# A change to a kernel

A Trainium2 kernel in Tile. Each change is traced through the code before it is run; then its result is given, and at the end why.

## The inputs

From the reference program:

~~~python
D_MODEL = 1024
BATCH = 1
SEQ = 512
DEPTH = 1
D_MIX = D_MODEL
HEAD_DIM = 64
D_ATTN = D_MIX // 2
N_HEADS = D_ATTN // HEAD_DIM
D_CONV = D_MIX - D_ATTN
D_IN = 3 * D_ATTN + 2 * D_CONV
CONV_WIDTH = 31
DILATED_BRANCHES = ((128, 1), (512, 4), (2048, 16))
ATTN_BLOCK = 128
N_GROUPS = 4
EXPERTS_PER_GROUP = 8
N_EXPERTS = N_GROUPS * EXPERTS_PER_GROUP
TOP_K_INNER = 2
D_EXPERT = D_MODEL // 2
MOE_BLOCK = 256
NORM_EPS = 1e-6
N_MOD = 6
CHUNK = 64
Q_BLOCK = 128
N_META = 16
SB_HEADS = 8
SB_HEAD_DIM = 64
GLA_HEADS = 4
GLA_HEAD_DK = 128
GLA_HEAD_DV = 256
GATE_RANK = 16
GATE_TAU = 16.0
D_FF = 2816
CONV_W = 3
N_BRANCHES = 2
EPS = 1e-6
SB_WIDTH = SB_HEADS * SB_HEAD_DIM
GLA_K_WIDTH = GLA_HEADS * GLA_HEAD_DK
GLA_V_WIDTH = GLA_HEADS * GLA_HEAD_DV
IN_WIDTHS = (SB_WIDTH, SB_WIDTH, SB_WIDTH, GLA_K_WIDTH, GLA_K_WIDTH, GLA_V_WIDTH, GLA_V_WIDTH, GATE_RANK, N_BRANCHES * D_MODEL)
_drawn_inputs = setup_inputs
def setup_inputs(seed=0):
    out = dict(first_inputs(seed))
    for name, value in second_inputs(seed + 1).items():
        if name != "x":
            out[name + "_2"] = value
    return out
def setup_inputs(seed=0):
    import zlib
    import numpy as np
    out = dict(_drawn_inputs(seed))
    spreads = {}
    factors = {'b_mod': 2.709,
     'g_norm1': 5.246,
     'conv_b': 8.0,
     'conv_ln_g': 7.401,
     'conv_ln_b': 7.242,
     'g_norm2': 3.135,
     'b_router_group': 8.0,
     'b_router_expert': 7.546,
     'gla_head_norm_2': 4.907,
     'norm_mix_post_2': 3.483,
     'norm_ffn_pre_2': 3.2,
     'conv_b_2': 5.098,
     'norm_ffn_post_2': 4.93}
    for name, (base, spread) in spreads.items():
        noise = np.random.default_rng([zlib.crc32(name.encode()), seed]).standard_normal(out[name].shape)
        drawn = base * np.exp(spread * noise) if base else spread * noise
        out[name] = __import__('jax').numpy.asarray(drawn.astype(out[name].dtype))
    for name, factor in factors.items():
        out[name] = (out[name] * factor).astype(out[name].dtype)
    return out
~~~

## The kernel

This version passes the check below. Parts that the changes do not touch are left out, as marked.

~~~python
import math
from contextlib import ExitStack
import numpy as np
import concourse.bass as bass
import concourse.tile as tile
import concourse.bacc as bacc
from concourse import mybir
from concourse.bass_utils import run_bass_kernel_spmd
F32 = mybir.dt.float32
F32R = mybir.dt.float32r
I32 = mybir.dt.int32
AF = mybir.ActivationFunctionType
OP = mybir.AluOpType
# ... lines 14 to 16 left out
P = 128
T = 512
D = 1024
KD = D // P
# ... lines 21 to 24 left out
NE = 32
DE = 512
COLS = [
    ("b_mod", 48), ("g_norm1", 8), ("w_router", 8 * 36), ("conv_b", 4), ("conv_ln_g", 4), ("conv_ln_b", 4),
    ("conv_w", 4 * 31), ("g_norm2", 8), ("c", 8),
    ("g_final", 8), ("norm_mix_pre", 8), ("b_gk", 4), ("gla_head_norm", 2),
# ... lines 31 to 37 left out
NCOL1 = COFF["g_final"][0]
# ... lines 39 to 41 left out
def pack_inputs(a):
    f = lambda n: np.asarray(a[n])
    parts = {
# ... lines 45 to 47 left out
        "g_norm2": col(f("g_norm2")), "g_final": col(f("g_final")),
# ... lines 49 to 68 left out
    R = lambda a0, n: range(a0, a0 + n * P, P)
# ... lines 70 to 128 left out
def block2_constants():
# ... lines 130 to 138 left out
    rst = np.ones((P, L), np.float32)
# ... lines 140 to 146 left out
    live = [[t, dt, g] for g, t, dt in gens]
# ... lines 148 to 161 left out
def build(nc, tc, I, out, dbg=None):
    with ExitStack() as ctx:
        _build(ctx, nc, tc, I, out, dbg or {})
def _build(ctx, nc, tc, I, out, dbg):
    mm = nc.tensor.matmul
    transpose = nc.tensor.transpose
    act = nc.scalar.activation
    tt = nc.vector.tensor_tensor
# ... lines 170 to 174 left out
    def flat(t):
        return t.rearrange("p a b -> p (a b)")
# ... lines 177 to 179 left out
    const = ctx.enter_context(tc.tile_pool(name="const", bufs=1))
    X = ExitStack()
    xp = X.enter_context(tc.tile_pool(name="X", bufs=1, side="right"))
# ... lines 183 to 218 left out
                t = ring[0].tile([P, 2048], F32, name="raw", tag="raw", bufs=ring[1])
# ... lines 220 to 264 left out
        mm(ps, lh, rh, start=first, stop=False)
        mm(ps, lh, rl, start=False, stop=False)
        mm(ps, ll, rh, start=False, stop=last)
    H2 = ExitStack()
    h2p = H2.enter_context(tc.tile_pool(name="H2", bufs=1, side="right"))
    A = ExitStack()
    big = A.enter_context(tc.tile_pool(name="A", bufs=1, side="right"))
# ... lines 272 to 274 left out
    def cc(name, i=0, n=1):
        o = COFF[name][0] + i
        return cpk1[:, o:o + n] if o < NCOL1 else cpk2[:, o - NCOL1:o - NCOL1 + n]
    xt2 = [xp.tile([P, 4, L], F32, name=f"x{h}") for h in range(2)]
    hT = [t[:, i, :] for t in xt2 for i in range(4)]
    xT = [t[:, NM:] for t in hT]
    ident = const.tile([P, P], F32, name="ident")
    ones = const.tile([P, P], F32, name="ones")
    nc.vector.memset(ones, 1.0)
# ... lines 284 to 297 left out
    NOV = 2 * T // (CAP + 1)
    raw0 = ctx.enter_context(tc.tile_pool(name="raw0", bufs=2))
    raw1 = ctx.enter_context(tc.tile_pool(name="raw1", bufs=2))
# ... lines 301 to 312 left out
    castp = A.enter_context(tc.tile_pool(name="cast", bufs=1, side="right"))
    A1 = ExitStack()
    early = A1.enter_context(tc.tile_pool(name="A1", bufs=1))
    PA = ExitStack()
    pp = PA.enter_context(tc.tile_pool(name="psumA", bufs=1, space=PSUM))
# ... lines 318 to 322 left out
    for h in range(2):
        mm(pc[:, h, :], ones[0:1, :], c1[:, h * 512:(h + 1) * 512], start=True, stop=True)
    act(crow_h2, flat(pc), AF.Silu)
    ccol = early.tile([P, KD], F32, name="ccol")
    tc.keep_in_program_order(act(ccol, cc("c", 0, KD), AF.Silu))
    ccols = early.tile([P, KD, 32], F32, name="ccols")
    for k in range(KD):
        nc.gpsimd.tensor_scalar(ccols[:, k, :], ones[:, 0:32], ccol[:, k:k + 1], None, OP.mult)
# ... lines 331 to 384 left out
    for before, p in zip([None, *items], [*items, None]):
# ... lines 386 to 417 left out
    nc.gpsimd.tensor_tensor(gfp, cc("g_final", 0, 8), cc("norm_mix_pre", 0, 8), OP.mult)
# ... lines 419 to 423 left out
    def mod_gen():
        crow = crow_h2
        for n, (j, h) in enumerate(mod_order):
# ... lines 427 to 443 left out
            if n == 20:
                crow = flat(u)[:, :D]
# ... lines 446 to 448 left out
            pinned(n < 2, tt(modc[:, c:c + 2], macc[:, c:c + 2], cc("b_mod", c, 2), OP.add))
# ... lines 450 to 454 left out
    def mod_columns():
        for ps, ev, c in rows_of:
# ... lines 457 to 460 left out
            tt(modc[:, c:c + 2], ps[:, 256:260:2], cc("b_mod", c, 2), OP.add)
# ... lines 462 to 464 left out
    for k in range(KD):
# ... lines 466 to 471 left out
        mm(pss[g, :], ones[:, 0:32], sq, start=(k < 4), stop=(k >= 4), skip_group_check=True)
    with tc.high_priority(offset=100):
        ev = big.tile([P, T], F32, name="ev", tag="sq", bufs=2)
        act(ev, pss, AF.Copy)
        mm(pst, ones, ev, start=True, stop=True)
# ... lines 477 to 486 left out
    def normed1(k0):
        next(mod)
        next(mod)
        stt(a1[:, k0:k0 + 2], modc[:, 8 + k0:10 + k0], 1.0, cc("g_norm1", k0, 2), OP.add, OP.mult)
# ... lines 491 to 542 left out
    def conv_gen():
        for m in range(4):
            for j in range(31 if m < 3 else 31 - NPT):
                src = u[:, m, 2 + j:2 + j + T]
                w = cc("conv_w", m * 31 + j)
                if j == 0:
                    ts(y[:, m, :], src, w, cc("conv_b", m), OP.mult, OP.add)
# ... lines 550 to 554 left out
        with tc.high_priority(offset=-300):
# ... lines 556 to 648 left out
    wr = lambda k: cc("w_router", 36 * k, 36)
# ... lines 650 to 653 left out
    nc.gpsimd.tensor_tensor(shr, cc("w_router", 0, KD * 36).rearrange("p (k n) -> p k n", n=36),
# ... lines 655 to 658 left out
    for k in range(KD):
        mm(ps[:, :36], ones, shr[:, k, :], start=(k == 0), stop=False)
    mm(ps[:, :36], ones[0:1, :], brow, start=False, stop=True)
    act(cbc, ps[:, :36], AF.Copy)
    A1.close()
    B = ExitStack()
    raw2 = B.enter_context(tc.tile_pool(name="raw2", bufs=6))
    ws.add_pool(raw2, 6, nmoe - 4)
    a2 = const.tile([P, KD], F32, name="a2")
    stt(a2, modc[:, 32:40], 1.0, cc("g_norm2", 0, 8), OP.add, OP.mult)
# ... lines 669 to 685 left out
    def router(st):
# ... lines 687 to 690 left out
        mm(plg[0][0:64, :], cc("w_router", 36 * m, 64), xs, start=(m == 0), stop=(m == KD - 1), skip_group_check=True)
        mm(plg[1][64:128, :], ones[:, 0:64], sq, start=(m == 0), stop=(m == KD - 1), skip_group_check=True)
# ... lines 693 to 709 left out
    def conv_norm():
        ps = p1("psl")
        for m in range(4):
            mm(ps, ones, y[:, m, :], start=(m == 0), stop=(m == 3))
        yield
        with tc.high_priority(offset=PCN):
# ... lines 716 to 719 left out
        with tc.high_priority(offset=PCN):
            tc.keep_in_program_order(nc.scalar.preload_act_table_set("natural_log_exp_and_others"))
            for m in range(4):
                sq = big.tile([P, T], F32, name="sqc", tag=("sq", "t512")[m % 2], bufs=2)
                act(sq, y[:, m, :], AF.Square)
                mm(ps2, ones, sq, start=(m == 0), stop=(m == 3))
# ... lines 726 to 730 left out
        with tc.high_priority(offset=PCN):
            for m in range(4):
                tt(y[:, m, :], y[:, m, :], r, OP.mult)
                act(y[:, m, :], y[:, m, :], AF.Silu, bias=cc("conv_ln_b", m), scale=cc("conv_ln_g", m))
# ... lines 735 to 737 left out
    def pe_taps():
        ps = p1("pyt")
        for i in range(NPT):
# ... lines 741 to 743 left out
            act(dg[:, i % 2, :], ident, AF.Copy, scale=cc("conv_w", 93 + j))
            mm(ps, dg[:, i % 2, :], u[:, 3, 2 + j:2 + j + T], start=(i == 0), stop=(i == NPT - 1))
        with tc.high_priority(offset=PCN):
            tt(y[:, 3, :], ps, y[:, 3, :], OP.add)
    cn = conv_norm()
    for m in range(6):
        if m == 3:
            pe_taps()
            nc.gpsimd.tensor_copy(flat(u)[:, :D], crow_h2)
# ... lines 753 to 760 left out
    for a in range(2):
        mt = big.tile([P, T], F32, name="mt", tag="t512", bufs=2)[:, :4 * NM].rearrange("p (k t) -> p k t", t=NM)
        act(mt, xt2[a][:, :, 0:NM], AF.Square)
        for k in range(4):
            mm(pm[:, :NM], ones, mt[:, k, :], start=(a == 0 and k == 0), stop=(a == 1 and k == 3))
    act(r1m, pm[:, :NM], AF.Sqrt, bias=epsb, scale=1.0 / D)
    nc.vector.reciprocal(r1m, r1m)
    for k in range(KD):
        nc.gpsimd.tensor_tensor(mnm[:, k, :], hT[k][:, 0:NM], r1m, OP.mult)
        nc.gpsimd.tensor_scalar(mnm[:, k, :], mnm[:, k, :], cc("norm_mix_pre", k), None, OP.mult)
# ... lines 771 to 789 left out
    with tc.high_priority(offset=50):
# ... lines 791 to 799 left out
    A.close()
    raw3 = B.enter_context(tc.tile_pool(name="raw3", bufs=5))
    ws.add_pool(raw3, 5, nmoe)
    M = ExitStack()
    mp = M.enter_context(tc.tile_pool(name="M", bufs=1, side="right"))
    ep = B.enter_context(tc.tile_pool(name="E", bufs=2))
    Q = ExitStack()
    rp = Q.enter_context(tc.tile_pool(name="R", bufs=1))
    lg = rp.tile([P, 4, 36], F32, name="lg")
    tt(lg, plg[:, :, 0:36], r4.to_broadcast([P, 4, 36]), OP.mult)
    PA.close()
    PB = ExitStack()
    pp = PB.enter_context(tc.tile_pool(name="psumB", bufs=1, space=PSUM))
# ... lines 813 to 815 left out
    FB = NPR + 2
    NB = FB + NOV
    sid = mp.tile([P, 2, 4], F32, name="sid")
    tsl = mp.tile([P, NB], F32, name="tsl")
    wsl = mp.tile([P, NB], F32, name="wsl")
# ... lines 821 to 823 left out
    h2h = wide(mp, "h2h", "h2h", F32R)[1]
    h2h = [h2h[:, i] for i in range(4)]
    hs2 = [[ep.tile([P, D], F32, name="h2s", tag="x", bufs=3)] for _ in range(3)]
    hs2.append([ep.tile([P, DE], F32, name="h2s", tag=t, bufs=1) for t in ("hs", "hT")])
    for i in range(4):
        act(h2h[i], h2[i], AF.Copy, scale=r4[:, i])
# ... lines 830 to 843 left out
    def scratch(tag, n, *shape):
        t = (rp if n < DE else ep).tile([P, n], F32, name=tag, tag=tag, bufs=1)[:, :math.prod(shape)]
        names = "abcd"[:len(shape)]
        return t.rearrange(f"p ({' '.join(names)}) -> p {' '.join(names)}", **dict(zip(names[1:], shape[1:])))
# ... lines 848 to 862 left out
    eg, es = scratch("s1", 256, 4, 4, 8), sm(4, 8)
# ... lines 864 to 877 left out
    trr = ep.tile([P, 4, 256], F32R, name="trr", tag="oh", bufs=1)
    trlr, onesr = trr[:, 0, 0:P], trr[:, 0, P:2 * P]
    nc.gpsimd.tensor_copy(trlr, trl)
    nc.gpsimd.tensor_copy(onesr, ones)
    psk = pms("psk")
    mm(psk[:, :P], trlr, flat(ohs), start=True, stop=False)
    for i in range(3):
        mm(psk[:, (i + 1) * NE:P], onesr, ohs[:, i:i + 1, :].to_broadcast([P, 3 - i, NE]), start=False, stop=(i == 2))
    rk = psk[:, :P].rearrange("p (i e) -> p i e", e=NE)
    low_rows(0)
    by_tile = lambda v: v[:, None, :].to_broadcast([P, 4, NE])
    def slots_to(dst, q):
        t = scratch("s1", 256, 2, 4, NE)
        tt(t, oh, q[:, None].to_broadcast([P, 2, 4, NE]), OP.mult)
        nc.vector.reduce_sum(dst, t, axis=AX.X)
    q = sm(4, NE)
    ts(q, rk, CAP - 0.5, 8.0 * T, OP.is_ge, OP.mult)
    tt(q, q, by_tile(e64), OP.add)
    tt(q, q, rk, OP.add)
    slots_to(sid0, q)
    def slots():
        tc.keep_in_program_order(nc.vector.reduce_sum(tot, ohs.bitcast(F32).rearrange("p i e -> p e i"), axis=AX.X))
        cn = pms("pcn")[:, :NE]
        mm(cn, ones, tot, start=True, stop=True)
        key, hot, c1, c2, pos, cap, base, t, d, nb, g = [sm(NE) for _ in range(11)]
        def best(oh, k):
            mx = sm(1)
            red(mx, k, axis=AX.X, op=OP.max)
            ts(oh, k, mx, None, OP.is_equal)
        def trade(oh, place):
            at, to = sm(1), sm(1)
            tt(t, oh, pos, OP.mult)
            nc.vector.reduce_sum(at, t, axis=AX.X)
            ts(at, at, float(place), None, OP.subtract)
            ts(to, at, -1.0, None, OP.mult)
            ts(t, pos, float(place), None, OP.is_equal)
            stt(pos, t, at, pos, OP.mult, OP.add)
            stt(pos, oh, to, pos, OP.mult, OP.add)
        stt(key, cn, float(NE), cand, OP.mult, OP.add)
        best(hot, key)
        stt(key, cn, -float(NE), cand, OP.mult, OP.add)
        stt(key, hot, -1.0e5, key, OP.mult, OP.add)
        best(c1, key)
        stt(key, c1, -1.0e5, key, OP.mult, OP.add)
        best(c2, key)
        copy(pos, iota[:, :NE])
        for oh_, place in ((hot, 2 * NPR), (c1, NE - 2), (c2, NE - 1)):
            trade(oh_, place)
        ts(cap, hot, float(CAP), float(CAP), OP.mult, OP.add)
        tt(t, c1, c2, OP.add)
        stt(cap, t, -float(CAP // 2), cap, OP.mult, OP.add)
        ts(t, pos, 2 * NPR + 0.5, float(CAP), OP.is_ge, OP.mult)
        stt(base, pos, float(CAP), t, OP.mult, OP.add)
        ts(t, pos, NE - 1.5, -float(CAP // 2), OP.is_ge, OP.mult)
        tt(base, base, t, OP.add)
        tt(d, cn, cap, OP.subtract)
        nbc = scratch("hs", DE, NE, 4)
        tt(nbc, bc(d, 4), thr[:, None, :].to_broadcast([P, NE, 4]), OP.is_ge)
        nc.vector.reduce_sum(nb, nbc, axis=AX.X)
        nc.vector.tensor_tensor_scan(cs, ones[:, :NE], nb, 0.0, OP.mult, OP.add)
        tt(g, cs, nb, OP.subtract)
        ts(g, g, 128.0, float(FB * P), OP.mult, OP.add)
        tt(g, g, cap, OP.subtract)
        tt(g, g, base, OP.subtract)
        tt(q, rk, by_tile(cap), OP.is_ge)
        tt(q, q, by_tile(g), OP.mult)
        tt(q, q, by_tile(base), OP.add)
        tt(q, q, rk, OP.add)
        slots_to(sid, q)
        eo = sm(NOV + 1 + NE)
        for n, tag in enumerate(("hs", "hT")):
            at = scratch(tag, DE, NE // 2, NE)
            tt(at, iota[:, n * NE // 2:][:, :NE // 2, None].to_broadcast([P, NE // 2, NE]),
               pos[:, None, :].to_broadcast([P, NE // 2, NE]), OP.is_equal)
            tt(at, at, io(NE, NE // 2), OP.mult)
            nc.vector.reduce_sum(eo[:, NOV + 1 + n * NE // 2:][:, :NE // 2], at, axis=AX.X)
        cmp_ = scratch("hs", DE, NOV, NE)
        tt(cmp_, iota[:, 0:NOV][:, :, None].to_broadcast([P, NOV, NE]),
           cs[:, None, :].to_broadcast([P, NOV, NE]), OP.is_ge)
        nc.vector.reduce_sum(eo[:, 0:NOV], cmp_, axis=AX.X)
        ts(eo[:, 0:NOV], eo[:, 0:NOV], float(NE - 1), None, OP.min)
        copy(eo[:, NOV:NOV + 1], cs[:, NE - 1:NE])
        copy(ovf, eo)
# ... lines 961 to 967 stand in the diff
        act(ge, gd, AF.Exp)
        nc.vector.reduce_sum(pg, ge, axis=AX.X)
        nc.vector.reciprocal(pg, pg)
        tc.keep_in_program_order(tt(ex, v2, v1, OP.subtract))
        act(ex, ex, AF.Exp)
        ts(den, ex, 1.0, None, OP.add)
        nc.vector.reciprocal(den, den)
        tt(wk[0], den, pg, OP.mult)
        tt(wk[1], wk[0], ex, OP.mult)
        pstab = pms("pstab")
        for k in range(2):
            blk, pos, c = sm(4), sm(4), scratch("s1", 256, 4, NB - 1)
            tc.keep_in_program_order(stt(c, io(NB - 1), 128.0, bc(sid[:, k, :], NB - 1), OP.mult, OP.subtract))
            ts(c, c, -127.5, None, OP.is_le)
            nc.vector.reduce_sum(blk, c, axis=AX.X)
            stt(pos, blk, -128.0, sid[:, k, :], OP.mult, OP.add)
            vv = scratch(("hs", "hT")[k], DE, 4, 3, NB)
            tt(vv[:, :, 0, :], io(NB), bc(blk, NB), OP.is_equal)
            tt(vv[:, :, 1, :], vv[:, :, 0, :], bc(tok, NB), OP.mult)
            tt(vv[:, :, 2, :], vv[:, :, 0, :], bc(wk[k], NB), OP.mult)
# ... lines 988 to 994 stand in the diff
        copy(wsl, pstab[:, 2 * NB:3 * NB])
    fixed = [False]
    def fix(i):
        return tc.keep_in_program_order(i) if fixed[0] else i
    def gather(base, n, sid, banks=()):
        x = [ep.tile([P, KD, P], F32, name="x", tag="x", bufs=3) for _ in range(n)]
        return x, gather_steps(base, x, sid, list(banks))
    def slots_of(base, x, sid):
        n = len(x) * P
        oh = ep.tile([P, 4, 256], F32R, name="oh", tag="oh", bufs=1)
        if base == 0.0:
            sp = sid
        else:
            sp = ep.tile([P, 2, 4], F32, name="sp", tag="sp")
            tc.keep_in_program_order(ts(sp, sid, base, None, OP.subtract))
        for i in range(4):
            ts(oh[:, i, :n], iota[:, :n], sp[:, 0, i:i + 1], None, OP.is_equal)
            stt(oh[:, i, :n], iota[:, :n], sp[:, 1, i:i + 1], oh[:, i, :n].bitcast(F32), OP.is_equal, OP.add)
            if i % 2:
                yield oh
    def rows_out(x):
        def out(k, ps):
            for b in range(len(x)):
                act(x[b][:, k, :], ps[:, b * P:(b + 1) * P], AF.Identity, bias=sh2(k))
                ts(x[b][:, k + 1, :], ps[:, 256 + b * P:][:, :P], sh2(k + 1), None, OP.add)
        return out
    def row_products(ps, oh, n, k, parts, tiles=range(4)):
        for i in tiles:
            for w in parts:
                fix(mm(ps[k // 2][:, k % 2 * 256:][:, :n], w[i][:, k * P:(k + 1) * P], oh[:, i, :n],
                       start=(i == 0 and w is h2h and k % 2 == 0), stop=(i == 3 and w is h2l and k % 2 == 1),
                       skip_group_check=True))
    def gather_steps(base, x, sid, banks):
        n, out = len(x) * P, rows_out(x)
        for oh in slots_of(base, x, sid):
            yield
        def products(k, parts, tiles=range(4)):
            row_products(ps, oh, n, k, parts, tiles)
        late, ps = None, {}
        done = len(banks)
        if done:
            ps = {k: b("psg") for k, b in enumerate(banks)}
            for i in range(4):
                for k in range(KD):
                    products(k, [h2h], [i])
        for k in range(KD):
            if k // 2 not in ps:
                ps[k // 2] = pms("psg")
            products(k, [h2l] if done else [h2h, h2l])
            if late is not None and k % 2 == 0:
                out(late, ps[late // 2])
            late = k - 1
            yield
        out(late, ps[late // 2])
        yield
    def run(g):
        for _ in g:
            pass
    def both(ps, l, w, i, first, last):
        for b in range(2):
            s = slice(CAP * b, CAP * b + CAP)
            fix(mm(ps[s, :], l[:, s], w[:, 2 * b + i, :], start=first, stop=last, skip_group_check=True))
    def three(ps, l, ws3, i, first, last):
        for g in range(4):
            s = slice(32 * g, 32 * g + 32)
            fix(mm(ps[s, :], l[:, s], ws3[max(g - 1, 0)][:, i, :], start=first, stop=last, skip_group_check=True))
    def gate_up(x, ps, p=None):
        one = p == HOT
        for k in range(KD):
            if p == TRI:
                if k % 4 == 0:
                    w = ws.several(3, 512)
                three(ps, x[:, k, :], w, k % 4, k == 0, k == KD - 1)
                yield
                continue
            if k % (4 if one else 2) == 0:
                w = ws.nxt(512)
            if one:
                fix(mm(ps, x[:, k, :], w[:, k % 4, :], start=(k == 0), stop=(k == KD - 1)))
            else:
                both(ps, x[:, k, :], w, k % 2, k == 0, k == KD - 1)
            yield
    def hidden_T(hs):
        pt = pms("pht")
        for k in range(4):
            fix(transpose(pt[:, k * P:(k + 1) * P], hs[:, k * P:(k + 1) * P], ident))
        return pt
    def hidden(pt, t=None):
        if t is None:
            t = ep.tile([P, 4, P], F32, name="hT", tag="hT", bufs=1)
        act(flat(t), pt, AF.Copy)
        return t
    def down(t, psd, p=None):
        one = p == HOT
        for k in range(4):
# ... lines 1090 to 1096 left out
            if k % 2 == 0 or not one:
                w = ws.nxt(512)
            for n in range(2):
                if one:
                    fix(mm(psd[n], t[:, k, :], w[:, k % 2 * 2 + n, :], start=(k == 0), stop=(k == 3)))
                else:
                    both(psd[n], t[:, k, :], w, n, k == 0, k == 3)
                yield
    def weighted(psd, w, spare=False):
        yh, yl = [(ep.tile([P, D], F32R, name="yx", tag="x", bufs=3) if spare else
                   yp.tile([P, D], F32R, name=n, tag=n)) for n in ("yh", "yl")]
        for n in range(2):
            s = slice(n * 512, (n + 1) * 512)
            act(yh[:, s], psd[n], AF.Copy, scale=w)
            stt(yl[:, s], psd[n], w, yh[:, s].bitcast(F32), OP.mult, OP.subtract)
        return yh, yl
    def slots_T(t, spare=False):
        o = ep.tile([P, T], F32R, name="ohT", tag="hT", bufs=1) if spare else yp.tile([P, T], F32R, name="ohT", tag="ohT")
        tc.keep_in_program_order(ts(o, iota, t, None, OP.is_equal))
        return o
    class RowSums:
        def __init__(self, ps):
            self.pss, self.bank, self.pend = ps("pss"), ps, []
        def ready(self, m):
            if m % 2 == 0:
                if m:
                    self.add()
                self.sq = ep.tile([P, KD, P], F32, name="sq", tag="x", bufs=3).rearrange("p (a k) n -> p a (k n)", a=2)
            act(self.sq[:, m % 2, :], xT[m], AF.Square)
            self.pend.append((m, self.sq[:, m % 2, :]))
        def add(self):
            for m, sq in self.pend:
                for n, w in enumerate((ones[:, 0:32], g2r[:, m, :])):
                    g = m % 2 * 2 + n
                    mm(self.pss[32 * g:32 * g + 32, :], w, sq, start=(m < 2), stop=(m >= 6), skip_group_check=True)
            self.pend = []
        def done(self):
            ev = ep.tile([P, DE], F32, name="ev", tag="hs", bufs=1)
            act(ev, self.pss, AF.Copy)
            s12 = self.bank("ps12")[:, :8].rearrange("p (i n) -> p i n", n=2)
            for i in range(4):
                mm(s12[:, i, :], ev[:, i * P:(i + 1) * P], sel, start=True, stop=True)
            r0, r1, r2 = [rs_[:, n, 1:5] for n in range(3)]
            act(r0, s12[:, :, 0], AF.Sqrt, bias=epsb, scale=1.0 / D)
            nc.vector.reciprocal(r0, r0)
            tt(r1, r0, r0, OP.mult)
            tt(r1, r1, s12[:, :, 1], OP.mult)
            act(r1, r1, AF.Sqrt, bias=epsb, scale=1.0 / D)
            nc.vector.reciprocal(r1, r1)
            tt(r2, r0, r1, OP.mult)
    def scatter(rows, o, bank, ready=lambda m: None):
        yh, yl = rows
        def add(m, ps):
            stt(xT[m], ps, gt2(m), xT[m], OP.mult, OP.add)
            ready(m)
        late = None
        for m in range(KD):
            ps = bank("psx")
            s = slice(m * P, (m + 1) * P)
            fix(mm(ps, yh[:, s], o, start=True, stop=False))
            fix(mm(ps, yl[:, s], o, start=False, stop=True))
            if late:
                add(*late)
            late = m, ps
            yield
        add(*late)
    side, xs = [], {}
    hs = {}
    nothing = lambda: (None for _ in range(8))
    def advance():
        for g in list(side):
            if next(g, g) is g:
                side.remove(g)
    def start_gather(p, sid, banks=()):
        n = 2
        x, g = gather(float(p * P), n, sid, banks)
        xs.update({p + i: x[i] for i in range(n)})
        side.append(g)
    start_gather(0, sid0, (pms, pms, pms, pdn))
    for n in range(7):
# ... lines 1177 to 1188 stand in the diff
        xs.update({p + i: x[i] for i in range(n)})
        *_, oh = slots_of(float(p * P), x, sid)
        yield
        out = rows_out(x)
        for k0 in (0, 4):
            ps = {k // 2: pms("psg") for k in (k0, k0 + 2)}
            for k in range(k0, k0 + 4):
                row_products(ps, oh, n * P, k, [h2h, h2l])
            for k in (k0, k0 + 2):
                out(k, ps[k // 2])
            yield
    def steps(g, n):
        for _ in range(n):
            next(g)
            advance()
    def close_item(q):
        tt(hs[q], hs[q], pu[q], OP.mult)
# ... lines 1206 to 1211 stand in the diff
        if q is not None:
            close_item(q)
        if nx not in xs:
            rest = pick(nx - nx % 2)
            next(rest)
        pg[p] = pgu("pgu")
        g = gate_up(xs[p], pg[p], p)
        steps(g, 4)
        if q is not None:
            pt = hidden_T(hs.pop(q))
            t = hidden(pt)
        if rest:
            next(rest)
        steps(g, 4)
        hs[p] = ep.tile([P, DE], F32, name="hs", tag="hs", bufs=1)
        act(hs[p], pg[p], AF.Silu)
        late = nothing()
        if q is not None:
            psd = [pdn("pdn"), pdn("pdn")]
            steps(down(t, psd, q), 8)
            o = slots_T(tsl[:, q:q + 1])
            late = scatter(weighted(psd, wsl[:, q:q + 1]), o, pms)
        if rest:
            next(rest)
        pu[p] = pgu("pgu")
        g = gate_up(xs[p], pu[p], p)
        for _ in range(2):
            steps(g, 4)
            for _ in range(4):
                next(late)
        run(late)
    q = items[-1]
    close_item(q)
    t = hidden(hidden_T(hs.pop(q)))
    fixed[0] = False
    psd = [pdn("pdn"), pdn("pdn")]
    o_last = slots_T(tsl[:, q:q + 1])
    run(down(t, psd))
    last = weighted(psd, wsl[:, q:q + 1])
    n_over = nc.values_load(ovf[0:1, NOV:NOV + 1], min_val=0, max_val=NOV)
    main = ws
    with tc.For_i(0, n_over, 1) as o:
        cols = ep.tile([P, 3], F32, name="cols")
        copy(cols[:, 0:1], ovb[:, bass.ds(o, 1)])
        copy(cols[:, 1:2], tsl[:, bass.ds(o + FB, 1)])
        copy(cols[:, 2:3], wsl[:, bass.ds(o + FB, 1)])
        e = nc.sync.value_load(ovf[0:1, bass.ds(o, 1)], min_val=0, max_val=NE - 1)
        ws = Stream([(I["w_moe"][bass.ds(e, 1), i, :, :].rearrange("a p n -> (a p) n"), (2048,), False)
                     for i in range(6)])
        ws.add_pool(raw2, 6)
        (x,), g = gather(cols[:, 0:1], 1, sid)
        run(g)
        pgo = [pgu("pg"), pgu("pu")]
        for h in range(2):
            run(gate_up(x, pgo[h], HOT))
        ho = ep.tile([P, DE], F32, name="hs", tag="hs", bufs=1)
        act(ho, pgo[0], AF.Silu)
        tt(ho, ho, pgo[1], OP.mult)
        t = hidden(hidden_T(ho), ep.tile([P, KD, P], F32, name="x", tag="x", bufs=3)[:, :4])
        pdo = [pdn("pdn"), pdn("pdn")]
        run(down(t, pdo, HOT))
        run(scatter(weighted(pdo, cols[:, 2:3], True), slots_T(cols[:, 1:2], True), pms))
    ws = main
    PB.close()
    PB = ExitStack()
    pp = PB.enter_context(tc.tile_pool(name="psumB2", bufs=1, space=PSUM))
    pns, psx, pdn, pvv = pb("ns", 1), pb("sx", 2), pb("dn", 2), pb("vv", 3)
    tc.keep_in_program_order(nc.scalar.preload_act_table_set("sqrt_and_others"))
    class Halves:
        def tile(self, shape, dt, name, tag, bufs):
            if tag == "whi":
                self.t = raw1.tile([P, 2048], dt, name="wsplit", tag="raw", bufs=2)
            return self.t[:, :1024] if tag == "whi" else self.t[:, 1024:]
    ws.pool, ws.rc, ws.rings, ws.lo = Halves(), 2, ws.rings[:1], tt
    ws.rings[0][3], ws.pin = len(plan), nmoe + 1
    ws.hold_at(nmoe + 2)
    ws.load()
    ws.cast(ws.i + 2)
    uh = wide(mp, "uh", "h2h", F32R)[0]
    ult, _ = halves("ul", F32R)
# ... lines 1292 to 1297 left out
    shift = ep.tile([P, DE], F32, name="shift", tag="hT", bufs=1)[:, :256]
# ... lines 1299 to 1308 left out
        raw = []
# ... lines 1310 to 1337 left out
    def spread(r, bank):
        dg = flat(ep.tile([P, KD, P], F32, name="dg", tag="x", bufs=3))[:, :T]
# ... lines 1340 to 1342 left out
        mm(ps, ones, dg, start=True, stop=True)
# ... lines 1344 to 1371 left out
    B.close()
    HP = ctx.enter_context(tc.tile_pool(name="H", bufs=1))
# ... lines 1374 to 1383 left out
    def psum_pool(name, n1, n2):
        st = ExitStack()
        pool = st.enter_context(tc.tile_pool(name=name, bufs=1, space=PSUM))
# ... lines 1387 to 1415 left out
    E = ((O5, NM + T // 2), (NM + T // 2, L))
    def part(ap, a):
        return ap[:, E[a][0]:E[a][1]]
    class Sums:
# ... lines 1420 to 1424 left out
        def flush(self, a, last=True):
            for sq in self.pend[a]:
                mm(self.ps[a], ones, part(sq, a), start=(self.n[a] == 0), stop=last)
# ... lines 1428 to 1445 left out
    for k in range(KD):
        stt(xT[k], xT[k], cc("g_final", k), rsf, OP.mult, OP.mult)
    dr = ctx.enter_context(tc.tile_pool(name="dram", bufs=1, space=DRAM))
# ... lines 1449 to 1451 left out
    M.close()
    H2.close()
    X.close()
    C = ExitStack()
    cp = C.enter_context(tc.tile_pool(name="C", bufs=1, side="right"))
# ... lines 1457 to 1484 left out
    sp_ = SB.enter_context(tc.tile_pool(name="SB", bufs=1, side="right"))
# ... lines 1486 to 1503 left out
    PB.close()
# ... lines 1505 to 1511 left out
    def decay(m):
        t, g = t5("ga"), t5("gg")
        for a in range(2):
# ... lines 1515 to 1517 left out
            act(t[:, s], ps, AF.Abs, bias=cc("b_gk", m))
            ts(g[:, s], ps, cc("b_gk", m), 0.0, OP.add, OP.min)
# ... lines 1520 to 1643 left out
    def sb_meta():
# ... lines 1645 to 1667 left out
        po = p1("psm")
        for h in range(8):
            b, hp = h % 2, h // 2
            mm(po[64 * b:64 * b + 64, hp * NM:(hp + 1) * NM], sv[:NM, 0, h * 64:(h + 1) * 64],
               z[:, (4 * b + hp) * NM:(4 * b + hp + 1) * NM], start=True, stop=True)
        copy(sbT[:, :, 0:NM], po[:, :4 * NM].rearrange("p (a t) -> p a t", t=NM))
# ... lines 1674 to 1710 left out
        slot = (7 * g + li) % 4
# ... lines 1712 to 1736 left out
    PS.close()
# ... lines 1738 to 1741 left out
    SB.close()
    GT = ExitStack()
    gp = GT.enter_context(tc.tile_pool(name="GT", bufs=1, side="right"))
# ... lines 1745 to 1765 left out
    def rec_gen():
        for c in range(5):
            n = P if c < 4 else NM
            if c < 4:
# ... lines 1770 to 1773 left out
                act(flat(kt), pt, AF.Copy)
# ... lines 1775 to 1777 left out
            for g in range(2):
                ps = p1("po")
# ... lines 1780 to 1811 left out
    GT.close()
    C.close()
    C = ExitStack()
    cp = C.enter_context(tc.tile_pool(name="C2", bufs=1, side="right"))
    PS.close()
# ... lines 1817 to 1827 left out
    ts(hn, cc("gla_head_norm", 0, 2), 1.0 / 32, None, OP.mult)
    oh, ol = rows(s8b("oha"), s8b("ohb")), rows(s8b("ola"), s8b("olb"))
    pn, pss = p2("pn"), []
    for d in range(2):
# ... lines 1832 to 1837 left out
        for a in range(2):
            for h in range(4):
                mm(pn[32 * h:32 * h + 32, a, :H5], ones[:, 0:32], ends(sqs[h])[:, a], start=(d == 0), stop=(d == 1),
# ... lines 1841 to 1849 left out
    for g in range(2):
        pss.append(gate_mm())
        for h in (2 * g, 2 * g + 1):
            pr = p2("pr")
            q = slice(32 * h, 32 * h + 32)
            for a in range(2):
                mm(pr[:, a, :H5], ones[q, :], ends(rh)[q, a], start=True, stop=True)
# ... lines 1857 to 1880 left out
    hT = rows(*hTt)
    mx = rows(s8("mxa"), s8("mxb"))
    PS.close()
# ... lines 1884 to 1896 left out
    def mix_out(m, a):
        ps = pso.pop((m, a))
        act(part(mx[m], a), ps, AF.Copy, scale=cc("norm_mix_post", m))
# ... lines 1900 to 1917 left out
        with tc.high_priority(offset=100):
            su.rstd(a, r, D)
    C.close()
    C = ExitStack()
    cp = C.enter_context(tc.tile_pool(name="C3", bufs=1, side="right"))
    nh = rows(s8("nha", F32R), s8("nhb", F32R))
    nl = rows(s8("nla", F32R), s8("nlb", F32R))
    def h_gen(a):
        for k in range(KD):
            with tc.high_priority(offset=200):
                t, h, g = cp.tile([P, T], F32, name="t", tag="y", bufs=3)[:, :E[a][1] - E[a][0]], part(hT[k], a), cc("norm_ffn_pre", k)
# ... lines 1929 to 1953 left out
            mm3(pg[:, s], wh[:, kk, :], wl[:, kk, :], nh[kk][:, x], nl[kk][:, x], kk == 0, kk == KD - 1)
            yield
    def ffn_mm(m):
        ps, pg = p2("pup"), p1("pg")
        if m == 0:
            wg, ws.order = None, True
            for a in range(2):
                g = h_gen(a)
                for _ in range(1):
                    next(g)
                if a == 0:
                    wu = ws.nxt(P)
                for n, _ in enumerate(up_gen(wu, ps, (a,))):
                    if n == 4 and wg is None:
                        wg = ws.nxt(P)
                    next(g, None)
                wg = wg or ws.nxt(P)
                run(gate_gen(wg, pg, slice(256 * a, 256 * a + 256)))
            ws.order = False
        else:
            run(up_gen(ws.nxt(P), ps))
            run(gate_gen(ws.nxt(P), pg))
        return ps, pg
    ah, al, alg = {}, {}, {}
    def ffn_tile(m, ps, pg):
        u = t5("u")[:, :2 * HC].rearrange("p (a b) -> p a b", b=HC)
        for a in range(2):
            o = NM - 2 + 256 * a
            tt(u[:, a], ps[:, a, :HC], r2[:, o:o + HC], OP.mult)
        y = cp.tile([P, T], F32, name="y", tag="y", bufs=3)
        y2 = y.rearrange("p (a b) -> p a b", b=256)
        act(y2, u[:, :, 0:256], AF.Identity, bias=cc("conv_b2", m), scale=cc("conv_w2", 3 * m))
        for j in (1, 2):
            stt(y2, u[:, :, j:j + 256], cc("conv_w2", 3 * m + j), y2, OP.mult, OP.add)
        act(y, y, AF.Gelu_apprx_tanh)
        nc.gpsimd.tensor_tensor(y, y, r2[:, NM:], OP.mult)
        tt(y, y, pg, OP.mult)
        ah[m] = cp.tile([P, T], F32R, name="ah", tag="ah", bufs=13)
        if m % 11 % 4 == 0:
            alg[0] = s8("al", F32R)
        al[m] = alg[0][:, m % 11 % 4, :T]
        split(ah[m], al[m], y)
    def flat_rows(*tiles):
        return [flat(t)[:, i * D:(i + 1) * D] for t in tiles for i in range(2)]
    h1t = [flat(s8("h1t"))[:, :2 * D].rearrange("p (i d) -> p i d", d=D) for _ in range(2)]
    gpost = cp.tile([P, D], F32, name="gpost")
    nc.gpsimd.dma_start(gpost, I["g_post"])
    ssq = cp.tile([P, 4, 2], F32, name="ssq")
    rt = cp.tile([P, 5], F32, name="rt")
    def residual_T(k):
        pt = p1("pt")
        for i in range(4):
            transpose(pt[:, i * P:(i + 1) * P], hT[k][:, NM + i * P:NM + (i + 1) * P], ident)
        for a in range(2):
            act(h1t[a][:, :, k * P:(k + 1) * P], pt[:, a * 256:(a + 1) * 256].rearrange("p (i d) -> p i d", d=P), AF.Copy)
    def down_mm(banks, half, f, i, w):
        s = slice(i * P, (i + 1) * P)
        mm3(banks[i], ah[f][:, s], al[f][:, s], w[0], w[1], f % 11 == 0, f % 11 == 10)
    def ffn_down(part, ev):
        for h in range(2):
            banks = [p1("pd") for _ in range(4)] if h == 1 else [t[:, i, :] for t in (p2("pd"), p2("pd")) for i in range(2)]
            f, ws_ = 11 * part, []
            for nf in (2, 2, 2, 2, 2, 1):
                w = ws.nxt(512)
                ws_ += [(f + q, (w[0][:, q, :], w[1][:, q, :])) for q in range(nf)]
                f += nf
                if nf == 1 or f % 11 != 10:
                    for i, q in ([(i, q) for q in ws_ for i in range(4)] if nf > 1 else
                                 [(i, q) for i in range(4) for q in ws_]):
                        down_mm(banks, h, q[0], i, q[1])
                    ws_ = []
            ev(h, banks)
    def keep(h, banks):
        for i in range(4):
            (copy if i % 2 else lambda o, x: act(o, x, AF.Copy))(f0[i][:, h * 512:(h + 1) * 512], banks[i])
    def finish(h, banks):
        s = slice(h * 512, (h + 1) * 512)
        for i in range(4):
            if h == 0:
                ots.append(cp.tile([P, D], F32, name="ot", tag="ot", bufs=4))
# ... lines 2034 to 2040 stand in the diff
                continue
            r = rt[:, i:i + 1]
            tt(r, ssq[:, i, 0:1], ssq[:, i, 1:2], OP.add)
            act(r, r, AF.Sqrt, bias=epsb, scale=1.0 / D)
            nc.vector.reciprocal(r, r)
            for a in range(2):
                c = slice(a * 512, (a + 1) * 512)
                stt(ot[:, c], ot[:, c], r, h1t[i // 2][:, i % 2, c], OP.mult, OP.add)
                if i == 3:
                    dma(out[0, i * P:(i + 1) * P, c], ot[:, c])
            if i < 3:
                dma(out[0, i * P:(i + 1) * P, :], ot)
    ots = []
    su = Sums([p1("psum"), p1("psum")])
    r2 = HP.tile([P, L], F32, name="rstd2", tag="rstd2", bufs=2)
    for half in range(2):
        for m in range(11 * half, 11 * half + 11):
            pss = ffn_mm(m)
            if m == 0:
                for a in range(2):
                    su.rstd(a, r2, D)
                for k in range(KD):
                    dump(f"h1_{k}", hT[k])
            ffn_tile(m, *pss)
            if 1 <= m <= KD:
                residual_T(m - 1)
        if half == 0:
            f0 = flat_rows(s8("f0a"), s8("f0b"))
        ffn_down(half, finish if half else keep)
    PS.close()
    C.close()
def kernel(**inputs):
    arrays = pack_inputs(inputs)
    nc = bacc.Bacc("TRN2", target_bir_lowering=False, num_devices=1)
    I = {k: nc.dram_tensor(k, v.shape, mybir.dt.from_np(v.dtype), kind="ExternalInput").ap()
         for k, v in arrays.items()}
    out = nc.dram_tensor("out", (1, T, D), F32, kind="ExternalOutput").ap()
    with tile.TileContext(nc) as tc:
        build(nc, tc, I, out)
    r = run_bass_kernel_spmd(nc, [arrays], core_ids=[0])
    return r.results[0]["out"]
~~~

## The check

Each version is built for the chip and then run in the instruction-level simulator with its race detector on. The run must end, and the outputs must be finite and agree with the reference within bounds. A version can fail by a data race, a semaphore race, a deadlock, NaN or inf, wrong values, a read of memory that it has not written, or a refusal by the build. The simulator fills memory that was never written with NaN and refuses most reads of bytes that still belong to an earlier tile. Tile gives a tile its slot at its first write; tiles of one tag take their slots in the order in which the code first writes them, while other ready work may be reordered; a deadlock over slots is found when the kernel is built.

## Change 1, to the kernel above

~~~diff
--- before.py
+++ after.py
@@ -961,7 +961,6 @@
         tc.keep_in_program_order(ts(ovb, iota[:, :NOV], 128.0, float(FB * P), OP.mult, OP.add))
     cs = sm(NE)
     def route_rest():
-        slots()
         gd, ge, pg, ex, den = sm(4, 4), sm(4, 4), sm(4), sm(4), sm(4)
         wk = [sm(4), sm(4)]
         tc.keep_in_program_order(tt(gd, lg[:, :, 0:4], bc(gmx, 4), OP.subtract))
@@ -988,7 +987,7 @@
             for i in range(4):
                 po = rp.tile([P, P], F32, name="po", tag="po", bufs=3)
                 ts(po, iota[:, :P], pos[:, i:i + 1], None, OP.is_equal)
-                mm(pstab[:, :3 * NB], po, flat(vv[:, i]), start=(k == 0 and i == 0), stop=(k == 1 and i == 3))
+                fix(mm(pstab[:, :3 * NB], po, flat(vv[:, i]), start=(k == 0 and i == 0), stop=(k == 1 and i == 3)))
         t = sm(NB)
         ts(t, pstab[:, :NB], 1000.0, -1000.0, OP.mult, OP.add)
         tt(tsl, pstab[:, NB:2 * NB], t, OP.add)
@@ -1177,12 +1176,8 @@
         advance()
         if n == 1:
             low_rows(1, 2, 3)
-    route_rest()
+    slots()
     g2r = mp.tile([P, KD, 32], F32, name="g2r")
-    for k in range(KD):
-        nc.gpsimd.tensor_scalar(g2r[:, k, :], ones[:, 0:32], cc("g_final", k), cc("g_final", k), OP.mult, OP.mult)
-    Q.close()
-    yp = B.enter_context(tc.tile_pool(name="Y", bufs=1))
     def pick(p):
         n = 2
         x = [ep.tile([P, KD, P], F32, name="x", tag="x", bufs=3) for _ in range(n)]
@@ -1206,6 +1201,13 @@
     pg, pu = {}, {}
     for at in range(len(items)):
         p, q = items[at], items[at - 1] if at else None
+        if at == 1:
+            fixed[0] = True
+            route_rest()
+            for k in range(KD):
+                nc.gpsimd.tensor_scalar(g2r[:, k, :], ones[:, 0:32], cc("g_final", k), cc("g_final", k), OP.mult, OP.mult)
+            Q.close()
+            yp = B.enter_context(tc.tile_pool(name="Y", bufs=1))
         nx = items[at + 1] if at + 1 < len(items) else p
         fixed[0] = at > 0
         rest = None
@@ -2034,7 +2036,7 @@
             z, ot = f0[i][:, s], ots[i]
             tt(z, banks[i], z, OP.add)
             act(t5("sqf")[:, :512], z, AF.Square, accum_out=ssq[:, i, h:h + 1])
-            (nc.gpsimd.tensor_tensor if h else tt)(ot[:, s], z, gpost[:, s], OP.mult)
+            tt(ot[:, s], z, gpost[:, s], OP.mult)
             if h == 0:
                 if i == 3:
                     act(rt[:, 4:], ssq[:, i, 0:1], AF.Sqrt)
~~~

### Trace

1. The diff, in order.
   - Hunk a: `route_rest` loses its call to `slots()`.
   - Hunk b: the eight `pstab` matmuls are wrapped in `fix(...)`. They read `po` (pool R, tag "po", 3 slots) and `vv` (pool E, tag "hs" for k=0, "hT" for k=1) and write a `pms` PSUM tile.
   - Hunk c: at the old call site `slots()` runs alone. The `g2r` fill, `Q.close()` and the opening of pool Y leave this place.
   - Hunk d: at the head of the item loop, for `at == 1`, `fixed[0] = True`, then `route_rest()`, the `g2r` fill, `Q.close()` and pool Y.
   - Hunk e: in `finish`, the product into `ot` moves to `tt` for both halves.

2. Names, hunks a and c. `slots()` uses `q`, `sid`, `rk`, `oh` and `cs` from the enclosing scope. It is called before the loop rebinds `q` to an item number, so `tt(q, rk, by_tile(cap), OP.is_ge)` still sees the tile from `q = sm(4, NE)`. `oh` is likewise not rebound in the printed lines of that scope before the call; the gather's `oh` is local to its generator. In the printed lines, `route_rest` uses its own `pg`, `pos`, `c`, `t`, and no outer `q`. `fix` and `fixed` are defined after `route_rest`, but both exist when it is called. Names resolve.

3. First readers of moved results. `tsl` and `wsl` are written at the end of `route_rest`. The first printed reader is `slots_T(tsl[:, q:q + 1])` under `if q is not None`, so at == 1, after the new call. At at == 0, `q` is None, and neither `tsl`, `wsl` nor `yp` is touched. `sid` is written by `slots()` through `slots_to(sid, q)`, before `pick` can use it. `g2r` is read in `RowSums.add`, later than at == 1. No read comes before its writer.

4. Pool lifetimes. Pool R now lives through item 0, and pool Y opens after `Q.close()`, in the same order as before. Pool Y is first needed at `weighted` and `slots_T` of at == 1. Nothing is held side by side that was not before, so space does not grow.

5. Slots of tag "hs" in pool E. `scratch` reads `t = (rp if n < DE else ep).tile([P, n], F32, name=tag, tag=tag, bufs=1)`; with n = DE = 512 the test `n < DE` is false, so the tile comes from `ep` with one slot. The item loop takes the same pool and tag: `hs[p] = ep.tile([P, DE], F32, name="hs", tag="hs", bufs=1)`. One slot, and both of these are users of it. Does one still hold it when the other needs it?

6. Trip at = 0 by hand. p = items[0], q = None. After the gate products, `act(hs[p], pg[p], AF.Silu)` is the first write, so items[0]'s tile takes the slot. The `slots()` scratch tiles of that tag came earlier and had their last reads (such as the `reduce_sum` over `cmp_`) inside `slots()`, so they free it. Then the `pu` products run. `hs[items[0]]` is not finished: its remaining accesses are `tt(hs[q], hs[q], pu[q], OP.mult)` in `close_item` and the four transposes in `hidden_T(hs.pop(q))`, all on trip at = 1.

7. Trip at = 1 by hand. The new block stands above `close_item(q)`. Within `route_rest`, k = 0: `vv = scratch(("hs", "hT")[k], DE, 4, 3, NB)` asks for tag "hs". Its first write is `tt(vv[:, :, 0, :], io(NB), bc(blk, NB), OP.is_equal)`. First writes of a tag follow code order, so `vv` comes after `hs[items[0]]` and must wait until that tile is released, which is after the transposes. By data alone this can still be satisfied: `close_item` and the transposes do not read `vv`, `tsl` or `wsl`. One question is whether a pin forbids that.

8. Pins on TensorE. The new block sets `fixed[0] = True` before the call, so `fix` returns `tc.keep_in_program_order(i)`. Therefore every `mm(pstab[:, :3 * NB], po, flat(vv[:, i]), ...)` is pinned. Later on the same trip `fixed[0] = at > 0` keeps it True. The gate products go through `fix(mm(...))` in `both`, `three` or the `HOT` branch, and `hidden_T` does `fix(transpose(pt[:, k * P:(k + 1) * P], hs[:, k * P:(k + 1) * P], ident))`. All are TensorE instructions, and in program order the eight `pstab` matmuls precede the transposes. The body of `keep_in_program_order` is not printed; its name states the order it keeps.

9. The chain closed:
   - transpose of `hs[items[0]]` comes after the `pstab` matmul of k = 0, i = 0 (pin);
   - that matmul comes after the three writes of `vv` (data);
   - the first write of `vv` comes after release of tag "hs" (one slot);
   - release comes after the transposes of `hs[items[0]]` (last accessors).

   This is a cycle with no timing in it. Could another slot serve? `bufs=1` says no. Could `vv` take the slot before item 0's tile? The Silu write precedes it in code order, so no.

10. Would the older arrangement have met the same ring? There `route_rest()` ran before the loop, when no `hs[p]` existed, and the matmuls were plain `mm`. The late call is what lets a ring form; the pin closes the one of step 9. For k = 1 the tag "hT" is free: `hidden` first writes its `hT` tile later on trip 1, and the `slots()` scratch on it has ended. Only the k = 0 half is trapped.

11. Hunk e. `tt(ot[:, s], z, gpost[:, s], OP.mult)` has all operands in SBUF, fp32, legal on VectorE. `ot` is then rescaled by `stt` on the same engine. The Trainium skill's Vector engine page warns that a same-engine read after write is not made safe by the pipeline drain and wants a semaphore; Tile tracks that dependency from the access patterns and supplies the waits. The `h == 0` half already used this form. No fault arises here.

12. `g2r` on GpSimd reads SBUF `ones` and `cpk` columns and writes SBUF, with the same operands as before; only its place changed, ahead of its readers.

13. Weighing: names, first reads, space and the last hunk close. The cycle of step 9 holds on every schedule that respects the pin and the single "hs" slot, and it would be met while the kernel is being scheduled, before any number is computed. The forecast is a slot deadlock found at the build, resting on `bufs=1` for "hs" and the new `fix` on the `pstab` matmuls.

Verdict before the run: it deadlocks (chance of passing: 4 in 100).

### Result

The version deadlocked.

~~~text
DeadlockException: Deadlock detected!
Tile uh_5838 (needed by I-5841, InstActivation from kernel.py::1295) is waiting for a slot of tag 'h2h' of pool 'M' (bufs=1); all of that tag's slots are held by h2h_2202.
Tile raw_2707 (needed by I-2708, InstDMACopy from kernel.py::225) is waiting for a slot of tag 'raw' (without tag= or offset=, a tile's tag is its name) of pool 'raw3' (bufs=5); all of that tag's slots are held by raw_2171, raw_2173, raw_2175, raw_2177, raw_2179.
Tile hs_2568 (needed by I-2569, InstTensorTensor from kernel.py::984) is waiting for a slot of tag 'hs' (without tag= or offset=, a tile's tag is its name) of pool 'E' (bufs=1); all of that tag's slots are held by hs_2496.
Tile po_2581 (needed by I-2582, InstTensorScalarPtr from kernel.py::989) is waiting for a slot of tag 'po' (without tag= or offset=, a tile's tag is its name) of pool 'R' (bufs=3); all of that tag's slots are held by po_2572, po_2575, po_2578.
Tile raw_2645 (needed by I-2646, InstDMACopy from kernel.py::223) is waiting for a slot of tag 'raw' (without tag= or offset=, a tile's tag is its name) of pool 'raw2' (bufs=6); all of that tag's slots are held by raw_2062, raw_2068, raw_2470, raw_2529, raw_2536, raw_2638.
If the tiles on a line above must be live at the same time, raise bufs= for their tag or give some of them another tag.
  line 2080, in kernel: with tile.TileContext(nc) as tc:
~~~

## Trying a fix

Step 9 found this ring: `hs_2568`, the k = 0 `vv` first written at line 984, waits for the one "hs" slot of pool E, held by `hs_2496`, item 0's tile. The three "po" tiles wait on the same blocked `pstab` matmuls. The call must follow the transposes.

~~~diff
--- before.py
+++ after.py
@@ -1202,11 +1202,4 @@
     for at in range(len(items)):
         p, q = items[at], items[at - 1] if at else None
-        if at == 1:
-            fixed[0] = True
-            route_rest()
-            for k in range(KD):
-                nc.gpsimd.tensor_scalar(g2r[:, k, :], ones[:, 0:32], cc("g_final", k), cc("g_final", k), OP.mult, OP.mult)
-            Q.close()
-            yp = B.enter_context(tc.tile_pool(name="Y", bufs=1))
         nx = items[at + 1] if at + 1 < len(items) else p
         fixed[0] = at > 0
@@ -1222,4 +1215,10 @@
         if q is not None:
             pt = hidden_T(hs.pop(q))
+            if at == 1:
+                route_rest()
+                for k in range(KD):
+                    nc.gpsimd.tensor_scalar(g2r[:, k, :], ones[:, 0:32], cc("g_final", k), cc("g_final", k), OP.mult, OP.mult)
+                Q.close()
+                yp = B.enter_context(tc.tile_pool(name="Y", bufs=1))
             t = hidden(pt)
         if rest:
~~~

The pinned transposes now precede the pinned `pstab` matmuls, so "hs" is free for the k = 0 `vv`. The k = 1 `vv` takes "hT" before `hidden` writes its tile there. `pstab` needs a second `pms` bank beside `pt`; the first gather already holds three. Pool Y still opens before `slots_T` and `weighted`. The remaining risk is an unprinted slot count or pin, which weighs little against the closed ring. Chance of passing: 84 in 100.

The patched version passed the check.

The run confirms that the build no longer deadlocks and that the outputs agree; the patched version was not run on a chip. The patch cures the ring and keeps the late call and the pins. It gives up running the `pstab` matmuls before the first four steps of trip 1's gate products and before the transposes; the last four steps still come after them. "The call must follow the transposes" is too strong: giving `vv` a free slot of another tag would also break the ring. No run tested the last hunk alone.

## Why change 1 failed

The rule that decides the case is that a tag with one slot passes to its next tile only after the last accessor of the tile that holds it. So no instruction that depends on the next tile may be held by pins ahead of an accessor of the holding tile on the same engine. The rule comes from `bufs=1`, the order of first writes stated in the check, and the build's message.

Before the change, `route_rest()` ran before any `hs[p]` existed and its matmuls were plain `mm`, so neither half of the ring was there.

On a chip. The build stops while the instructions are being ordered, so no program exists and nothing reaches a chip.

The trace in hindsight. The forecast was right. Step 9 decided it, joining the single "hs" slot of steps 5 to 7 to the pin of step 8. The message gives the waiting tile and its tag; that the holder is item 0's tile is an inference from tile order, and the code supports it.

Step 8 inferred the effect of `keep_in_program_order` from its name, since its body is not printed; the deadlock agrees with that reading, and so does the pass once the transposes precede the `pstab` matmuls. Steps 11 and 12 cleared the last product and `g2r`. The failing build ended too early to test them; the patched version keeps the new product and still fills `g2r` on trip 1, and it passed the check.

To carry over. When a block is moved into a loop and its matmuls gain a program-order pin, list the tags whose tiles it writes and check whether live tiles can hold every slot of a tag (with `bufs=1`, one tile is enough) until an instruction that is pinned behind the block's matmuls on their engine.
